# Re-pipelining the sample-attention loop (score matmuls issued a unit early, softmax exponentials as a separate step, key-transpose evacuation on one engine) and splitting the start-up parameter semaphore

A Trainium2 kernel in raw Bass, reviewed for correctness before it was run.

## The reference

~~~python
import functools
import jax, jax.numpy as jnp
from jax import lax
import numpy as np
D_MODEL = 1024
BATCH = 1
SEQ = 256
DEPTH = 1
DEC_BATCH = 8
DEC_SEQ = 8
PAST_LEN = 1024
PAGE_SIZE = 128
HEAD_DIM = 64
CONV_WIDTH = D_MODEL // 4
CONV_GROUPS = CONV_WIDTH // HEAD_DIM
FOX_HEADS = (3 * D_MODEL // 8) // HEAD_DIM
MOBA_HEADS = (3 * D_MODEL // 8) // HEAD_DIM
FOX_WIDTH = FOX_HEADS * HEAD_DIM
MOBA_WIDTH = MOBA_HEADS * HEAD_DIM
MIX_WIDTH = CONV_WIDTH + FOX_WIDTH + MOBA_WIDTH
SHORT_CONV_W = 3
FFN_CONV_W = 3
D_FF = 2816
MOBA_BLOCK = 256
MOBA_TOPK = 3
Q_BLOCK = 128
LN_EPS = 1e-5
DN_ALPHA = (2 * DEPTH) ** 0.25
DN_BETA = (8 * DEPTH) ** -0.25
ATTN_SCALE = HEAD_DIM ** -0.5
IN_SIZES = (CONV_WIDTH, CONV_WIDTH, CONV_WIDTH,
            FOX_WIDTH, FOX_WIDTH, FOX_WIDTH, FOX_HEADS,
            MOBA_WIDTH, MOBA_WIDTH, MOBA_WIDTH)
N_IN = sum(IN_SIZES)
kernel_name = "hymba_conv_fox_moba_decoder_step"
def layer_norm(x, g, b):
    xf = x.astype(jnp.float32)
    mu = jnp.mean(xf, axis=-1, keepdims=True)
    var = jnp.mean(jnp.square(xf - mu), axis=-1, keepdims=True)
    y = (xf - mu) * lax.rsqrt(var + LN_EPS) * g.astype(jnp.float32) + b.astype(jnp.float32)
    return y.astype(x.dtype)
def causal_dwconv(u, prev, w):
    width = w.shape[0]
    t = u.shape[1]
    ext = jnp.concatenate([prev.astype(u.dtype), u], axis=1)
    out = ext[:, 0:t] * w[0]
    for j in range(1, width):
        out = out + ext[:, j:j + t] * w[j]
    return out, ext[:, t:]
def split_cols(p):
    parts, off = [], 0
    for n in IN_SIZES:
        parts.append(p[..., off:off + n])
        off += n
    return parts
def gather_pages(pool, page_table):
    g = pool[page_table]
    return g.reshape((g.shape[0], g.shape[1] * g.shape[2]) + g.shape[3:])
def alibi_slopes(n_heads):
    return jnp.asarray(2.0 ** (-8.0 * np.arange(1, n_heads + 1) / n_heads), jnp.float32)
def fox_logits(q, k, fq, fk, tq, sk):
    s = jnp.einsum("bqhd,bshd->bhqs", q, k).astype(jnp.float32) * ATTN_SCALE
    s = s + jnp.transpose(fq, (0, 2, 1))[:, :, :, None] - jnp.transpose(fk, (0, 2, 1))[:, :, None, :]
    return jnp.where(sk[None, :] <= tq[:, None], s, -jnp.inf)
def fox_prompt(q, k, v, logf):
    g, t, h, d = q.shape
    cum = jnp.cumsum(logf.astype(jnp.float32), axis=1)
    pos = jnp.arange(t)
    def one_block(i):
        st = i * Q_BLOCK
        qb = lax.dynamic_slice_in_dim(q, st, Q_BLOCK, axis=1)
        fb = lax.dynamic_slice_in_dim(cum, st, Q_BLOCK, axis=1)
        s = fox_logits(qb, k, fb, cum, st + jnp.arange(Q_BLOCK), pos)
        p = jax.nn.softmax(s, axis=-1)
        return jnp.einsum("bhqs,bshd->bqhd", p.astype(v.dtype), v)
    out = lax.map(one_block, jnp.arange(t // Q_BLOCK))
    return jnp.transpose(out, (1, 0, 2, 3, 4)).reshape(g, t, h * d)
def fox_sample(q, k, v, logf, k_past, v_past, logf_past):
    g, t, h, d = q.shape
    p_len = k_past.shape[1]
    cum_p = jnp.cumsum(logf_past.astype(jnp.float32), axis=1)
    cum_n = cum_p[:, -1:] + jnp.cumsum(logf.astype(jnp.float32), axis=1)
    tq = p_len + jnp.arange(t)
    s_past = fox_logits(q, k_past.astype(q.dtype), cum_n, cum_p, tq, jnp.arange(p_len))
    s_new = fox_logits(q, k, cum_n, cum_n, tq, tq)
    p = jax.nn.softmax(jnp.concatenate([s_past, s_new], axis=-1), axis=-1).astype(v.dtype)
    out = (jnp.einsum("bhqs,bshd->bqhd", p[..., :p_len], v_past.astype(v.dtype))
           + jnp.einsum("bhqs,bshd->bqhd", p[..., p_len:], v))
    return out.reshape(g, t, h * d)
def moba_attend_seq(q, tq, k_seq, v_seq):
    l, h, d = k_seq.shape
    nb = l // MOBA_BLOCK
    kb = k_seq.reshape(nb, MOBA_BLOCK, h, d).transpose(2, 0, 1, 3)
    vb = v_seq.reshape(nb, MOBA_BLOCK, h, d).transpose(2, 0, 1, 3)
    means = jnp.mean(kb.astype(jnp.float32), axis=2)
    own = tq // MOBA_BLOCK
    gate = jnp.einsum("qhd,hnd->qhn", q.astype(jnp.float32), means)
    gate = jnp.where(jnp.arange(nb)[None, None, :] < own[:, None, None], gate, -jnp.inf)
    n_sel = min(MOBA_TOPK, nb)
    _, top = lax.top_k(gate, n_sel)
    tq_n = tq.shape[0]
    own_b = jnp.broadcast_to(own[:, None, None], (tq_n, h, 1)).astype(top.dtype)
    blocks = jnp.concatenate([top, own_b], axis=-1)
    sel_ok = jnp.arange(n_sel)[None, None, :] < own[:, None, None]
    ok = jnp.concatenate([jnp.broadcast_to(sel_ok, (tq_n, h, n_sel)),
                          jnp.ones((tq_n, h, 1), dtype=bool)], axis=-1)
    hidx = jnp.arange(h)[None, :, None]
    kg = kb[hidx, blocks]
    vg = vb[hidx, blocks]
    s = jnp.einsum("qhd,qhnkd->qhnk", q, kg).astype(jnp.float32) * ATTN_SCALE
    dist = tq[:, None, None, None] - (blocks[..., None] * MOBA_BLOCK + jnp.arange(MOBA_BLOCK))
    s = s - alibi_slopes(h)[None, :, None, None] * dist.astype(jnp.float32)
    s = jnp.where(ok[..., None] & (dist >= 0), s, -jnp.inf)
    p = jax.nn.softmax(s.reshape(tq_n, h, -1), axis=-1).reshape(s.shape)
    out = jnp.einsum("qhnk,qhnkd->qhd", p.astype(v_seq.dtype), vg)
    return out.reshape(tq_n, h * d)
def moba_prompt(q, k, v):
    g, t, h, d = q.shape
    lp = -(-t // MOBA_BLOCK) * MOBA_BLOCK
    pad = ((0, 0), (0, lp - t), (0, 0), (0, 0))
    kp, vp = jnp.pad(k, pad), jnp.pad(v, pad)
    nqb = t // Q_BLOCK
    qb = q.reshape(g * nqb, Q_BLOCK, h, d)
    seq_id = jnp.repeat(jnp.arange(g), nqb)
    start = jnp.tile(jnp.arange(nqb) * Q_BLOCK, g)
    def one_block(args):
        qi, si, st = args
        return moba_attend_seq(qi, st + jnp.arange(Q_BLOCK), kp[si], vp[si])
    out = lax.map(one_block, (qb, seq_id, start))
    return out.reshape(g, t, h * d)
def moba_sample(q, k, v, k_past, v_past):
    g, t, h, d = q.shape
    p_len = k_past.shape[1]
    total = p_len + t
    lp = -(-total // MOBA_BLOCK) * MOBA_BLOCK
    pad = ((0, 0), (0, lp - total), (0, 0), (0, 0))
    k_all = jnp.pad(jnp.concatenate([k_past.astype(k.dtype), k], axis=1), pad)
    v_all = jnp.pad(jnp.concatenate([v_past.astype(v.dtype), v], axis=1), pad)
    tq = p_len + jnp.arange(t)
    return jax.vmap(lambda qi, ki, vi: moba_attend_seq(qi, tq, ki, vi))(q, k_all, v_all)
def trunk_layer(x, c, conv_prev, ffn_prev, fox_fn, moba_fn,
                w_ada, b_ada, w_in, b_f, conv_w, w_o, ln1_g, ln1_b,
                w_up, ffn_conv_w, ffn_conv_b, w_down, ln2_g, ln2_b):
    g, t, _ = x.shape
    ada = jax.nn.silu(c) @ w_ada + b_ada
    sh_a, sc_a, gt_a, sh_f, sc_f, gt_f = [a[:, None, :] for a in jnp.split(ada, 6, axis=-1)]
    h = x * (1 + sc_a) + sh_a
    cb, cc, cx, fq, fk, fv, ff, mq, mk, mv = split_cols(h @ w_in)
    conv_out, conv_state = causal_dwconv(cc * cx, conv_prev, conv_w)
    y_conv = cb * conv_out
    def heads(a):
        return a.reshape(g, t, -1, HEAD_DIM)
    logf = jax.nn.log_sigmoid((ff + b_f).astype(jnp.float32))
    y_fox = fox_fn(heads(fq), heads(fk), heads(fv), logf)
    y_moba = moba_fn(heads(mq), heads(mk), heads(mv))
    mixed = jnp.concatenate([y_conv, y_fox.astype(x.dtype), y_moba.astype(x.dtype)], axis=-1) @ w_o
    x = layer_norm(DN_ALPHA * x + (1 + gt_a) * mixed, ln1_g, ln1_b)
    h = x * (1 + sc_f) + sh_f
    up, ffn_state = causal_dwconv(h @ w_up, ffn_prev, ffn_conv_w)
    gate, val = jnp.split(up + ffn_conv_b, 2, axis=-1)
    y_ffn = (jax.nn.silu(gate) * val) @ w_down
    x = layer_norm(DN_ALPHA * x + (1 + gt_f) * y_ffn, ln2_g, ln2_b)
    new_state = (heads(fk), heads(fv), logf.astype(x.dtype), heads(mk), heads(mv), conv_state, ffn_state)
    return x, new_state
def setup_inputs(seed: int = 0) -> dict:
    key = jax.random.key(seed)
    ks = jax.random.split(key, 32)
    n_pages = PAST_LEN // PAGE_SIZE
    n_used = DEC_BATCH * n_pages
    n_pool = n_used + max(1, n_used // 4)
    def nrm(k, shape, s=1.0):
        return s * jax.random.normal(k, shape, jnp.float32)
    x_prompt = nrm(ks[0], (BATCH, SEQ, D_MODEL))
    x_sample = nrm(ks[1], (DEC_BATCH, DEC_SEQ, D_MODEL))
    cache_fox_k = nrm(ks[2], (DEPTH, n_pool, PAGE_SIZE, FOX_HEADS, HEAD_DIM))
    cache_fox_v = nrm(ks[3], (DEPTH, n_pool, PAGE_SIZE, FOX_HEADS, HEAD_DIM))
    cache_fox_logf = jax.nn.log_sigmoid(3.0 + nrm(ks[4], (DEPTH, n_pool, PAGE_SIZE, FOX_HEADS)))
    cache_moba_k = nrm(ks[5], (DEPTH, n_pool, PAGE_SIZE, MOBA_HEADS, HEAD_DIM))
    cache_moba_v = nrm(ks[6], (DEPTH, n_pool, PAGE_SIZE, MOBA_HEADS, HEAD_DIM))
    state_conv = nrm(ks[7], (DEPTH, DEC_BATCH, SHORT_CONV_W - 1, CONV_WIDTH))
    state_ffn = nrm(ks[8], (DEPTH, DEC_BATCH, FFN_CONV_W - 1, 2 * D_FF))
    page_table = jax.random.permutation(ks[9], n_pool)[:n_used].reshape(DEC_BATCH, n_pages).astype(jnp.int32)
    c_prompt = nrm(ks[10], (BATCH, D_MODEL))
    c_sample = nrm(ks[11], (DEC_BATCH, D_MODEL))
    w_ada = nrm(ks[12], (DEPTH, D_MODEL, 6 * D_MODEL), 0.2 * D_MODEL ** -0.5)
    b_ada = nrm(ks[13], (DEPTH, 6 * D_MODEL), 0.02)
    w_in = nrm(ks[14], (DEPTH, D_MODEL, N_IN), D_MODEL ** -0.5)
    b_f = 3.0 + nrm(ks[15], (DEPTH, FOX_HEADS), 0.5)
    conv_w = nrm(ks[16], (DEPTH, SHORT_CONV_W, CONV_WIDTH), SHORT_CONV_W ** -0.5)
    w_o = nrm(ks[17], (DEPTH, MIX_WIDTH, D_MODEL), DN_BETA * MIX_WIDTH ** -0.5)
    ln1_g = 1.0 + nrm(ks[18], (DEPTH, D_MODEL), 0.05)
    ln1_b = nrm(ks[19], (DEPTH, D_MODEL), 0.02)
    w_up = nrm(ks[20], (DEPTH, D_MODEL, 2 * D_FF), D_MODEL ** -0.5)
    ffn_conv_w = nrm(ks[21], (DEPTH, FFN_CONV_W, 2 * D_FF), FFN_CONV_W ** -0.5)
    ffn_conv_b = nrm(ks[22], (DEPTH, 2 * D_FF), 0.02)
    w_down = nrm(ks[23], (DEPTH, D_FF, D_MODEL), DN_BETA * D_FF ** -0.5)
    ln2_g = 1.0 + nrm(ks[24], (DEPTH, D_MODEL), 0.05)
    ln2_b = nrm(ks[25], (DEPTH, D_MODEL), 0.02)
    return {"x_prompt": x_prompt, "x_sample": x_sample,
            "cache_fox_k": cache_fox_k, "cache_fox_v": cache_fox_v, "cache_fox_logf": cache_fox_logf,
            "cache_moba_k": cache_moba_k, "cache_moba_v": cache_moba_v,
            "state_conv": state_conv, "state_ffn": state_ffn, "page_table": page_table,
            "c_prompt": c_prompt, "c_sample": c_sample,
            "w_ada": w_ada, "b_ada": b_ada, "w_in": w_in, "b_f": b_f, "conv_w": conv_w, "w_o": w_o,
            "ln1_g": ln1_g, "ln1_b": ln1_b, "w_up": w_up, "ffn_conv_w": ffn_conv_w,
            "ffn_conv_b": ffn_conv_b, "w_down": w_down, "ln2_g": ln2_g, "ln2_b": ln2_b}
def reference(x_prompt, x_sample, cache_fox_k, cache_fox_v, cache_fox_logf, cache_moba_k, cache_moba_v,
              state_conv, state_ffn, page_table, c_prompt, c_sample,
              w_ada, b_ada, w_in, b_f, conv_w, w_o, ln1_g, ln1_b,
              w_up, ffn_conv_w, ffn_conv_b, w_down, ln2_g, ln2_b):
    xp, xs = x_prompt, x_sample
    states_p, states_s = [], []
    for l in range(DEPTH):
        params = (w_ada[l], b_ada[l], w_in[l], b_f[l], conv_w[l], w_o[l], ln1_g[l], ln1_b[l],
                  w_up[l], ffn_conv_w[l], ffn_conv_b[l], w_down[l], ln2_g[l], ln2_b[l])
        zc = jnp.zeros((xp.shape[0], SHORT_CONV_W - 1, CONV_WIDTH), xp.dtype)
        zf = jnp.zeros((xp.shape[0], FFN_CONV_W - 1, 2 * D_FF), xp.dtype)
        xp, st_p = trunk_layer(xp, c_prompt, zc, zf, fox_prompt, moba_prompt, *params)
        states_p.append(st_p)
        fox_fn = functools.partial(fox_sample,
                                   k_past=gather_pages(cache_fox_k[l], page_table),
                                   v_past=gather_pages(cache_fox_v[l], page_table),
                                   logf_past=gather_pages(cache_fox_logf[l], page_table))
        moba_fn = functools.partial(moba_sample,
                                    k_past=gather_pages(cache_moba_k[l], page_table),
                                    v_past=gather_pages(cache_moba_v[l], page_table))
        xs, st_s = trunk_layer(xs, c_sample, state_conv[l], state_ffn[l], fox_fn, moba_fn, *params)
        states_s.append(st_s)
    fk_p, fv_p, flf_p, mk_p, mv_p, conv_p, ffn_p = [jnp.stack([s[i] for s in states_p]) for i in range(7)]
    fk_s, fv_s, flf_s, mk_s, mv_s, conv_s, ffn_s = [jnp.stack([s[i] for s in states_s]) for i in range(7)]
    return (xp, xs, fk_p, fv_p, flf_p, mk_p, mv_p, conv_p, ffn_p,
            fk_s, fv_s, flf_s, mk_s, mv_s, conv_s, ffn_s)
_drawn_inputs = setup_inputs
def setup_inputs(seed=0):
    import zlib
    import numpy as np
    out = dict(_drawn_inputs(seed))
    spreads = {}
    factors = {'cache_fox_logf': 5.074, 'ln1_b': 2.693, 'ffn_conv_b': 6.814, 'ln2_b': 2.812}
    for name, (base, spread) in spreads.items():
        noise = np.random.default_rng([zlib.crc32(name.encode()), seed]).standard_normal(out[name].shape)
        drawn = base * np.exp(spread * noise) if base else spread * noise
        out[name] = __import__('jax').numpy.asarray(drawn.astype(out[name].dtype))
    for name, factor in factors.items():
        out[name] = (out[name] * factor).astype(out[name].dtype)
    return out
~~~

## The kernel before

This version passed the check below.

Parts that the change does not touch are left out, as marked.

~~~python
from contextlib import ExitStack
import numpy as np
import concourse.bass as bass
from concourse import mybir
ALU = mybir.AluOpType
ACT = mybir.ActivationFunctionType
AX = mybir.AxisListType
F32 = mybir.dt.float32
F32R = mybir.dt.float32r
I32 = mybir.dt.int32
P = 128
D = 1024
KC = D // P
TP = 256
NSEQ, TS = 8, 8
ROWS = TP + NSEQ * TS
HD = 64
NH = 6
NPAIR = NH // 2
WID = NH * HD
CONVW = 256
PAST, PAGE = 1024, 128
NPG = PAST // PAGE
BLK = 256
NBLK = PAST // BLK
DFF = 2816
FC = DFF // P
NIN = 3 * CONVW + 6 * WID + NH
EPS = 1e-5
ALPHA = 2.0 ** 0.25
SCALE = HD ** -0.5
NEG = -1.0e30
SLOPES = [float(np.float32(2.0 ** (-8.0 * (h + 1) / NH))) for h in range(NH)]
QR = 32
SR = NPAIR * QR
SLOT = 3 * 1024
NSLOT = 4
NUNIT = 3
EXT = TP + 2
XW = EXT + NSEQ * (TS + 2)
XO = XW - 2
C_ID, C_TRI, C_CM, C_MD, C_BT, C_END = np.cumsum([0, 128, 128, 256, 256, 64]).tolist()
T_AP, T_AN, T_MN, T_IX, T_END = np.cumsum([0, PAST, NSEQ * 64, NSEQ * 64, NBLK]).tolist()
# ... lines 44 to 46 left out
P_C = 3 * P
NPAR = 4 * P
TILES = [("ff", 3 * CONVW + 3 * WID, NH)]
# ... lines 50 to 52 left out
T_WO = len(TILES)
TILES += [("wo", P * j, P) for j in range(KC)]
T_UP = len(TILES)
for i in range(FC):
    TILES += [("gate", P * i, P), ("val", P * (FC + i), P)]
T_DN = len(TILES)
TILES += [("down", P * j, P) for j in range(KC)]
NT = len(TILES)
DN_PARTS = [(0, 8), (8, 16), (16, 22)]
# ... lines 62 to 66 left out
UNITS = make_units()
FIRST_UNIT = {t: n for n, (t, _, _) in reversed(list(enumerate(UNITS)))}
LAST_UNIT = {t: n for n, (t, _, _) in enumerate(UNITS)}
NU = 2 * NSEQ
NSTEP = 2 * NH * 2
ADA_EARLY = 6
# ... lines 73 to 83 left out
def make_schedule():
# ... lines 85 to 104 left out
    for t in range(T_WO):
# ... lines 106 to 120 left out
        while steps < want:
            s.append(("pscore", steps))
            if steps >= 1:
                s.append(("ptr", steps - 1))
            if steps >= 2:
                s.append(("ppv", steps - 2))
            steps += 1
    s += [("ptr", NSTEP - 1), ("ppv", NSTEP - 2), ("conv", 0), ("ppv", NSTEP - 1)]
    assert ada == 16 and steps == NSTEP
    s += [("kt", 0), ("qk", 0)]
    for u in range(NU):
        if u + 1 < NU:
            s.append(("kt", u + 1))
        s.append(("pv", u))
        if u + 1 < NU:
            s.append(("qk", u + 1))
        s.append(("ot", u))
    s.append(("mix", 0))
    for t in range(T_WO, T_UP):
        s += tile(t)
    s += [("norm", 0), ("h", 1)]
    for t in range(T_UP, T_DN):
        s += tile(t)
    s.append(("states", 0))
    for t in range(T_DN, NT):
        s += tile(t)
    s.append(("norm", 1))
    return s
SCHEDULE = make_schedule()
# ... lines 150 to 165 left out
LOADS = make_loads()
LOAD_AT = {key: n for n, key in enumerate(LOADS)}
EARLY_OUTS = 16 * 12
PIECES = {"k": NPG, "v": NPG, "up": 2, "x": 2}
# ... lines 170 to 172 left out
KEY_AT = {t: n for n, t in enumerate((4, 5, 6, 13, 14, 15))}
VAL_AT = {t: n for n, t in enumerate((7, 8, 9, 16, 17, 18))}
CV_T = 19
QK_TILES = (7, 16)
# ... lines 177 to 185 left out
def decoder_kernel(nc, io):
# ... lines 187 to 194 left out
    with ExitStack() as ctx:
        def sem(name):
            return ctx.enter_context(nc.semaphore(name))
        def sb(name, shape, dt=F32, where=ctx):
            return where.enter_context(nc.sbuf_tensor(name, shape, dt))
# ... lines 200 to 261 left out
        late.close()
        stage = k_row[:, :, :, :].rearrange("p a b c -> p (a b c)")
        st_par = stage[:, 0:4 * P].rearrange("p (i f) -> p i f", f=P)
        st_ffn = stage[:, 4 * P:10 * P].rearrange("p (i f) -> p i f", f=P)
        st_lf = stage[0:NSEQ * NPG, 10 * P:16 * P].rearrange("p (s h) -> p s h", h=NH)
        cs_r = ps_sb[0:36, 0, 0:P]
        uc_rows = uc[:, :, :, :].rearrange("p a b c -> p (a b c)")[:, 0:P]
        ps = ctx.enter_context(nc.psum_tensor("ps", [P, 8, 512], F32))
        slot_in = [sem(f"slot_in{i}") for i in range(NSLOT)]
        cst_in, tab_in, par_in, stf_in, misc_in, ptr_in, ptc_in, lf_in = (
            sem(n) for n in ("cst_in", "tab_in", "par_in", "stf_in", "misc_in", "ptr_in", "ptc_in", "lf_in"))
        out_done = sem("out_done")
        hi_ready, lo_ready = sem("hi_ready"), sem("lo_ready")
        unit_done = sem("unit_done")
        tile_free = sem("tile_free")
        act_tmp, act_hi, act_lo = sem("act_tmp"), sem("act_hi"), sem("act_lo")
        full34, free34, free56 = sem("full34"), sem("free34"), sem("free56")
        full7, free7 = sem("full7"), sem("free7")
        consts_set, pool_fence, silu_c, sct_ready, alibi_set = (
            sem(n) for n in ("consts_set", "pool_fence", "silu_c", "sct_ready", "alibi_set"))
        ada_mm, ar_ready, scaled, fr_act, fr_dve, lv_ready = (
            sem(n) for n in ("ada_mm", "ar_ready", "scaled", "fr_act", "fr_dve", "lv_ready"))
        logf_row, st_rows_ps, lvq_ready = sem("logf_row"), sem("st_rows_ps"), sem("lvq_ready")
        p_max, p_exp, p_norm, ptr_done, conv_state = (
            sem(n) for n in ("p_max", "p_exp", "p_norm", "ptr_done", "conv_state"))
        ppv_done = sem("ppv_done")
        kt_ps, kt_a, kt_d, qk_done, s_dve, s_max, s_exp = (
            sem(n) for n in ("kt_ps", "kt_a", "kt_d", "qk_done", "s_dve", "s_max", "s_exp"))
        pt_ps, pt_sb, pv_done, o_ready, ot_ps, ot_done = (
            sem(n) for n in ("pt_ps", "pt_sb", "pv_done", "o_ready", "ot_ps", "ot_done"))
        centred, squared, summed, std_ready, normed, affine = (
            sem(n) for n in ("centred", "squared", "summed", "std_ready", "normed", "affine"))
        prev_set, saved, conv0, conv_done, silu_done, hid_f, hid_h, hid_l, st_rows, y_rows = (
            sem(n) for n in ("prev_set", "saved", "conv0", "conv_done", "silu_done", "hid_f", "hid_h", "hid_l",
                             "st_rows", "y_rows"))
        dve_own, act_own = sem("dve_own"), sem("act_own")
        block = ctx.enter_context(nc.Block())
        def slot_of(key):
# ... lines 300 to 327 left out
        def _(sp):
            def freed(key):
                kind, i = key
                if kind == "x":
                    sp.wait_ge(full34, 4 + KC)
                elif kind == "ada":
                    sp.wait_ge(ada_mm, i + 1)
                elif kind == "k":
                    sp.wait_ge(kt_ps, 6 * (i + 1))
                elif kind == "v":
                    sp.wait_ge(pv_done, i + 1)
                else:
                    last = max(n for n, u in enumerate(UNITS) if load_of_tile(u[0]) == key)
                    sp.wait_ge(lo_ready, last + 1)
            sp.dma_start(cst[:, :], io["cst"]).then_inc(cst_in, 16)
            for n, key in enumerate(LOADS):
                kind, i = key
                s, got = n % NSLOT, slot_in[n % NSLOT]
                if n >= NSLOT:
                    freed(LOADS[n - NSLOT])
                dst = ring[:, s, :]
                if kind == "x":
                    xv = dst.rearrange("p (r d) -> p r d", d=D)
                    sp.dma_start(xv[:, 0:2, :], x_p).then_inc(got, 16)
                    sp.dma_start(xv[0:64, 2, :], x_s).then_inc(got, 16)
                elif kind == "ada":
                    sp.dma_start(dst.rearrange("p (k n) -> p k n", n=3 * P),
                                 w_ada[:, :, 3 * P * i:3 * P * (i + 1)]).then_inc(got, 16)
                elif kind == "in":
# ... lines 357 to 363 left out
                elif kind == "up":
                    two = dst[:, 0:2 * KC * P].rearrange("p (j k n) -> p j k n", j=2, n=P)
                    for j in range(2):
                        c0 = (i + FC * j) * P
                        sp.dma_start(two[:, j], w_up[:, :, c0:c0 + P]).then_inc(got, 16)
                elif kind == "down":
                    sp.dma_start(dst[:, 0:FC * P].rearrange("p (k n) -> p k n", n=P),
                                 w_down[:, :, P * i:P * (i + 1)]).then_inc(got, 16)
                else:
                    if key == ("k", 0):
                        sp.wait_ge(ptr_in, 16)
                    b, fox_moba = divmod(i, 2)
                    pool = pools[kind == "v"][fox_moba]
# ... lines 377 to 383 left out
        def _(pool):
            outs = 0
            def store(dst, src):
                nonlocal outs
                pool.dma_start(dst, src).then_inc(out_done, 16)
                outs += 16
            fence = 0
            def fenced(ins):
                nonlocal fence
                fence += 1
                ins.then_inc(pool_fence, 1)
            pool.wait_ge(ptc_in, 16)
            pool.indirect_dma_start(
                out=st_lf.rearrange("p s h -> p (s h)"), out_offset=None, in_=lf_pool,
                in_offset=bass.IndirectOffsetOnAxis(ap=pt_col[:, 0:1], axis=0)).then_inc(lf_in, 16)
            pool.memset(sct[:, :, :], 0.0).then_inc(consts_set, 1)
            pool.memset(ones[:, :], 1.0).then_inc(consts_set, 1)
            pool.memset(eps[:, :], EPS).then_inc(consts_set, 1)
            pool.memset(qz[:, :, :, :, :], 0.0).then_inc(consts_set, 1)
            pool.memset(qs[:, :, :, :, :], 0.0).then_inc(consts_set, 1)
            pool.wait_ge(cst_in, 16)
            for h in range(NH):
                pool.tensor_scalar(p_alibi[:, h, :], cst[:, C_MD:C_MD + TP], SLOPES[h], None,
                                   ALU.mult).then_inc(alibi_set, 1)
            for what, i in SCHEDULE:
# ... lines 409 to 431 left out
                elif what == "kt" and i % 2 == 0:
                    b = i // 2
                    if i == 0:
                        pool.wait_ge(lv_ready, 1)
                        pool.wait_ge(out_done, EARLY_OUTS)
                        pool.wait_ge(free7, NSTEP // 4)
                        pool.tensor_copy(lvnq[:, :, :], lvn[:, :].unsqueeze(2).to_broadcast([64, NH, TS]))
                    else:
                        pool.wait_ge(qk_done, i - 1)
                    pool.tensor_copy(
                        lvq[:, :, :, :], lv[:, :, NPG * b:NPG * (b + 1)].rearrange("p h j -> p j h").unsqueeze(3)
# ... lines 443 to 465 left out
                elif what == "norm" and i == 1:
# ... lines 467 to 469 left out
                    store(io["y_sample"].rearrange("b t d -> (b t) d"), y[0:64, 2, :])
            pool.wait_ge(out_done, outs)
        @block.tensor
        def _(pe):
# ... lines 474 to 485 left out
                return ps[:, 5 + (n56 - 1) % 2, :]
            def to_rows(src):
                bank = bank34()
                pe.transpose(bank[:, 0:P], src[:, 0:P], ident)
                pe.transpose(bank[:, P:2 * P], src[:, P:2 * P], ident)
                pe.transpose(bank[0:64, 2 * P:3 * P], src[:, 2 * P:ROWS], ident).then_inc(full34, 1)
            for what, i in SCHEDULE:
                if what == "setup":
                    pe.wait_ge(cst_in, 16)
                    pe.wait_ge(par_in, 16 * 12)
                    for j, rows in ((3, 9 * KC), (0, P_FB + 2 * FC), (1, 4 * FC), (2, 2 * FC + 6 + 32)):
                        if j == 3:
                            pe.wait_ge(silu_c, 1)
                        bank = bank34()
                        pe.transpose(bank[:, 0:rows], st_par[0:rows, j, :], ident[0:rows, 0:rows]).then_inc(full34, 1)
                    landed(pe, ("x", 0))
                    xv = ring[:, 0, :].rearrange("p (r d) -> p r d", d=D)
                    for k in range(KC):
                        bank = bank34()
                        pe.transpose(bank[:, 0:P], xv[:, 0, P * k:P * k + P], ident)
                        pe.transpose(bank[:, P:2 * P], xv[:, 1, P * k:P * k + P], ident)
                        pe.transpose(bank[:, 2 * P:ROWS], xv[0:64, 2, P * k:P * k + P],
                                     ident[0:64, 0:64]).then_inc(full34, 1)
                    pe.wait_ge(stf_in, 32)
                    for j in range(2):
                        bank = bank34()
# ... lines 512 to 514 left out
                        ins.then_inc(full34, 1)
                    pe.wait_ge(lf_in, 16)
                    bank = bank34()
                    for h in range(NH):
# ... lines 519 to 523 left out
                    pe.matmul(bank[0:1, 0:NH * 64], ones[:, 0:1], lv[:, :, :].rearrange("p h n -> p (h n)"),
                              start=True, stop=True).then_inc(full34, 1)
                elif what == "ada":
                    if i == 0:
# ... lines 528 to 596 left out
                elif what == "ppv":
# ... lines 598 to 601 left out
                    if i % 4 == 0 and i >= 4:
                        pe.wait_ge(free7, i // 4)
                    for c in range(qt + 1):
                        ins = pe.matmul(ps[64 * hh:64 * hh + 64, 7, P * qt:P * qt + P],
# ... lines 606 to 610 left out
                    bank = bank34()
                    pe.transpose(bank[0:36, 0:P], cs_t[:, :], ident).then_inc(full34, 1)
                elif what == "kt":
                    landed(pe, ("k", i))
                    pages = cache_slot("k", i)
                    if i == 0:
                        pe.wait_ge(free34, n34)
                    for p in range(NPAIR):
                        for half in range(2):
                            if 3 * i + p >= 1:
                                pe.wait_ge((kt_a, kt_d)[half], 3 * i + p)
                            for j in range(4):
                                ins = pe.transpose(ps[:, 3 + half, P * j:P * j + P],
                                                   pages[:, 4 * half + j, P * p:P * p + P], ident)
                            ins.then_inc(kt_ps, 1)
                elif what == "qk":
                    b, kind = divmod(i, 2)
                    pe.wait_ge(kt_a, 3 * (i + 1))
                    pe.wait_ge(kt_d, 3 * (i + 1))
                    if i == 0:
                        pe.wait_ge(tile_free, T_WO)
                    else:
                        pe.wait_ge(s_dve, i)
                        pe.wait_ge(s_exp, i)
                    if kind == 0:
                        pe.wait_ge(lvq_ready, b + 1)
                    for half in range(2):
                        for p in range(NPAIR):
                            pe.matmul(ps[QR * p:QR * p + QR, half, :], qs[:, kind, p, b, :],
                                      kt[:, p, 512 * half:512 * half + 512], start=True, stop=kind == 1)
                    for p in range(NPAIR):
                        ins = pe.matmul(ps[QR * p:QR * p + QR, 2, 0:64], qs[:, kind, p, b, :],
                                        kt_new[:, NPAIR * kind + p, TP:ROWS], start=True, stop=kind == 1)
                    if kind == 0:
                        for j in range(NPG):
                            for p in range(NPAIR):
                                pe.matmul(ps[QR * p:QR * p + 16, j // 4, P * (j % 4):P * (j % 4) + P],
                                          lvq[:, j, 2 * p:2 * p + 2, :].rearrange("p h q -> p (h q)"),
                                          tri, start=False, stop=j % 4 == 3)
                        for p in range(NPAIR):
                            ins = pe.matmul(ps[QR * p:QR * p + 16, 2, 0:64], lvnq[:, 2 * p:2 * p + 2, :].rearrange("p h q -> p (h q)"),
                                            cst[0:64, C_BT:C_BT + 64], start=False, stop=True)
                    ins.then_inc(qk_done, 1)
                elif what == "pv":
                    b, kind = divmod(i, 2)
                    pe.wait_ge(s_exp, i + 1)
                    if i == 0:
                        pe.wait_ge(free56, n56)
                        pe.wait_ge(free7, NSTEP // 4)
                    else:
                        pe.wait_ge(pt_sb, 2 * i)
# ... lines 662 to 687 left out
                elif what == "norm":
                    pe.wait_ge(centred, (KC + 1) * i + 1)
                    pe.matmul(ps[:, 3, 0:ROWS], ones[:, 0:P], zsum[:, :], start=True, stop=True).then_inc(summed, 1)
                    for k in range(KC):
                        pe.wait_ge(squared, KC * i + k + 1)
# ... lines 693 to 714 left out
        def _(act):
            own = 0
            def then(ins):
                nonlocal own
                own += 1
                ins.then_inc(act_own, 1)
                act.wait_ge(act_own, own)
            def hidden_hi(c):
                act.wait_ge(hid_f, c + 1)
                act.activation(hid_hi[:, c, :], hid[:, c % 2, :], ACT.Copy).then_inc(hid_h, 1)
            act.dma_start(st_par[0:KC, 3, :], io["c_prompt"].rearrange("b (k f) -> (b k) f", f=P)).then_inc(par_in, 16)
            act.dma_start(st_par[KC:9 * KC, 3, :], io["c_sample"].rearrange("b (k f) -> (b k) f", f=P)).then_inc(par_in, 16)
            act.dma_start(st_par[0:48, 0, :], io["b_ada"].rearrange("l (c f) -> (l c) f", f=P)).then_inc(par_in, 16)
            for name, at in (("ln1_g", P_G1), ("ln1_b", P_B1), ("ln2_g", P_G2), ("ln2_b", P_B2)):
                act.dma_start(st_par[at:at + KC, 0, :], io[name].rearrange("l (c f) -> (l c) f", f=P)).then_inc(par_in, 16)
            act.dma_start(st_par[P_FB:P_FB + 2 * FC, 0, :],
                          io["ffn_conv_b"].rearrange("l (c f) -> (l c) f", f=P)).then_inc(par_in, 16)
            taps = io["ffn_conv_w"].rearrange("l w (c f) -> (l w c) f", f=P)
            act.dma_start(st_par[0:4 * FC, 1, :], taps[0:4 * FC]).then_inc(par_in, 16)
            act.dma_start(st_par[0:2 * FC, 2, :], taps[4 * FC:6 * FC]).then_inc(par_in, 16)
            act.dma_start(st_par[2 * FC:2 * FC + 6, 2, :],
                          io["conv_w"].rearrange("l w (c f) -> (l w c) f", f=P)).then_inc(par_in, 16)
            act.dma_start(st_par[2 * FC + 6:2 * FC + 38, 2, :],
                          io["state_conv"].rearrange("l b t (c f) -> (l b t c) f", f=P)).then_inc(par_in, 16)
            pt = io["page_table"]
            act.dma_start(pt_col[:, :], pt.rearrange("b j -> (b j)").rearrange("(n a) -> n a", a=1)).then_inc(ptc_in, 16)
            act.dma_start(pt_row[:, :], pt.rearrange("b j -> (b j)").rearrange("(a n) -> a n", a=1)).then_inc(ptr_in, 16)
            act.dma_start(wff[:, :, :], w_in[:, :, TILES[0][1]:TILES[0][1] + NH]).then_inc(misc_in, 16)
            act.dma_start(bf_c[:, :], io["b_f"].rearrange("l h -> h l")).then_inc(misc_in, 16)
            stf = io["state_ffn"].rearrange("l b t (c f) -> (l b t c) f", f=P)
            act.dma_start(st_ffn[:, 0:5, :], stf[0:5 * P].rearrange("(i p) f -> p i f", p=P)).then_inc(stf_in, 16)
            act.dma_start(st_ffn[0:64, 5, :], stf[5 * P:]).then_inc(stf_in, 16)
            n56 = 0
            for what, i in SCHEDULE:
                if what == "setup":
                    act.wait_ge(par_in, 16 * 12)
                    act.activation(st_par[0:9 * KC, 3, :], st_par[0:9 * KC, 3, :], ACT.Silu).then_inc(silu_c, 1)
                elif what == "ada":
                    n56 += 1
                    act.wait_ge(ada_mm, i + 1)
                    if i >= 2:
                        act.wait_ge(full34, USE34[("adat", i - 2)])
                    act.activation(ar[:, i % 2, :], ps[:, 5 + (n56 - 1) % 2, 0:3 * P], ACT.Copy).then_inc(free56, 1)
                elif what == "h":
                    for k in range(KC):
                        act.wait_ge(act_tmp, KC * i + k + 1)
                        if k == 0 and i == 1:
                            act.wait_ge(unit_done, T_UP)
                        act.activation(a_hi[:, k, :], tmp[:, k % 2, :], ACT.Copy).then_inc(act_hi, 1)
                elif what == "mix":
                    act.wait_ge(unit_done, T_WO)
                    act.wait_ge(ot_done, NU)
                    for k in range(KC):
                        act.activation(a_hi[:, k, :], mix[:, k, :], ACT.Copy).then_inc(act_hi, 1)
                elif what == "split":
                    t, k0, nk = UNITS[i]
# ... lines 771 to 773 left out
                    else:
                        act.wait_ge(misc_in, 32)
                    if i >= NUNIT:
                        act.wait_ge(unit_done, i - NUNIT + 1)
                    act.activation(w_hi[:, i % NUNIT, 0:nk, 0:TILES[t][2]], raw_unit(i), ACT.Copy).then_inc(hi_ready, 1)
                elif what == "evac" and i < T_WO:
                    name = TILES[i][0]
# ... lines 781 to 793 left out
                    else:
                        dst = (kt_new[:, KEY_AT[i], :] if i in KEY_AT else vt[:, VAL_AT[i], :] if i in VAL_AT
                               else cv[:, i - CV_T, :])
                        act.activation(dst, src, ACT.Copy).then_inc(tile_free, 1)
                elif what == "forget":
                    act.wait_ge(tile_free, 1)
# ... lines 800 to 808 left out
                elif what == "ptr":
# ... lines 810 to 814 left out
                    act.activation(pp_t[:, i % 2, 0:n, :],
                                   ps[:, 5 + (n56 - 1) % 2, 0:P * n].rearrange("p (c n) -> p c n", n=P),
                                   ACT.Copy).then_inc(free56, 1)
                elif what == "kt":
                    if i == 0:
                        act.wait_ge(out_done, EARLY_OUTS)
                        act.wait_ge(free7, NSTEP // 4)
                        act.wait_ge(free34, USE34[("conv", 0)])
                        act.dma_start(tab[:, :], io["tab"]).then_inc(tab_in, 16)
                    else:
                        act.wait_ge(qk_done, i)
                    for p in range(NPAIR):
                        act.wait_ge(kt_ps, 6 * i + 2 * p + 1)
                        act.activation(kt[:, p, 0:512], ps[:, 3, :], ACT.Copy).then_inc(kt_a, 1)
                elif what == "qk":
                    b, kind = divmod(i, 2)
                    act.wait_ge(s_max, i + 1)
                    if i >= 1:
                        act.wait_ge(pt_ps, 2 * i)
                    m = sm[:, i % 2, :]
                    if kind == 0:
                        act.activation(p_sb[:, 0:PAST].rearrange("p (a n) -> p a n", a=2), ps[0:SR, 0:2, :], ACT.Exp,
                                       bias=m[:, 0:1], scale=SCALE, accum_out=m[:, 8:9])
                        act.activation(p_sb[:, PAST:], sn_sb[:, :], ACT.Exp, bias=m[:, 0:1],
                                       accum_out=m[:, 9:10]).then_inc(s_exp, 1)
                    else:
                        for n in range(NBLK):
                            act.activation(p_sb[:, BLK * n:BLK * n + BLK], s_sb[:, BLK * n:BLK * n + BLK], ACT.Exp,
                                           bias=m[:, 4 + n:5 + n], accum_out=m[:, 8 + n:9 + n])
                        act.activation(p_sb[:, PAST:], sn_sb[:, :], ACT.Exp, bias=m[:, 0:1],
                                       accum_out=m[:, 8 + NBLK:9 + NBLK]).then_inc(s_exp, 1)
                elif what == "pv":
                    act.wait_ge(pt_ps, 2 * i + 1)
                    if i >= 1:
                        act.wait_ge(pv_done, i)
                    act.activation(p_t[:, 0:5, :], ps[:, 5, 0:5 * SR].rearrange("p (j n) -> p j n", n=SR),
                                   ACT.Copy).then_inc(pt_sb, 1)
                    act.wait_ge(pt_ps, 2 * i + 2)
                    act.activation(p_t[:, 5:NPG, :], ps[:, 6, 0:3 * SR].rearrange("p (j n) -> p j n", n=SR), ACT.Copy)
                    act.activation(p_t[0:64, NPG, :], ps[0:64, 6, 3 * SR:4 * SR], ACT.Copy).then_inc(pt_sb, 1)
                elif what == "norm":
                    g, b = (P_G1, P_B1) if i == 0 else (P_G2, P_B2)
# ... lines 857 to 868 left out
                elif what == "evac" and T_UP <= i < T_DN:
# ... lines 870 to 881 left out
                    act.activation(u[:, 2:EXT], ps[:, i % 3, 0:TP], ACT.Copy)
                    act.activation(seq_cols(u)[:, :, 2:], sample(ps[:, i % 3, :]), ACT.Copy).then_inc(tile_free, 1)
                    act.wait_ge(tile_free, i + 1)
                    act.wait_ge(prev_set, k + 1)
# ... lines 886 to 895 left out
        def _(dve):
            own = 0
            n34 = 0
            def then(ins):
                nonlocal own
                own += 1
# ... lines 902 to 933 left out
            for what, i in SCHEDULE:
# ... lines 935 to 968 left out
                elif what == "adat":
                    bank = full()
                    src = bank[:, 0:3 * P].rearrange("p (m g r) -> p m r g", g=4, r=QR)[:, :, 0:9, :]
                    dve.tensor_reduce(ada[:, 3 * i:3 * i + 3, :], src, AX.X, ALU.add).then_inc(free34, 1)
                    dve.wait_ge(free34, n34)
                    b = par[:, P_ADA + 3 * i:P_ADA + 3 * i + 3].unsqueeze(2).to_broadcast([P, 3, 9])
                    then(dve.tensor_tensor(ada[:, 3 * i:3 * i + 3, :], ada[:, 3 * i:3 * i + 3, :], b, ALU.add))
                elif what == "h":
                    shift, scale = (0, 8) if i == 0 else (24, 32)
                    for k in range(KC + 1):
                        if k < KC:
# ... lines 980 to 987 left out
                            dve.tensor_tensor(
                                t, t, ada[:, shift + k, 1:9].unsqueeze(2).to_broadcast([P, NSEQ, TS]),
                                ALU.add).then_inc(act_tmp, 1)
                        if k >= 1:
                            n = 2 * KC * i + k
# ... lines 993 to 1028 left out
                elif what == "pscore":
# ... lines 1030 to 1038 left out
                    dve.scalar_tensor_tensor(out=s, in0=bank[:, TP - n:TP], scalar=SCALE, in1=add,
                                             op0=ALU.mult, op1=ALU.add).then_inc(free34, 1)
                    dve.wait_ge(free34, n34)
                    dve.tensor_reduce(pm[:, i % 2, 0:1], s, AX.X, ALU.max, negate=True).then_inc(p_max, 1)
                elif what == "ptr":
                    n = P * (i % 2 + 1)
# ... lines 1045 to 1048 left out
                elif what == "ppv":
                    if i % 4 == 3:
                        c = 2 + i // 4
                        dve.wait_ge(ppv_done, i + 1)
                        dve.tensor_copy(mix[:, c, 0:TP], ps[:, 7, 0:TP]).then_inc(free7, 1)
                elif what == "conv":
                    dve.wait_ge(tile_free, T_WO)
                    work = vt[:, :, :].rearrange("p a n -> p (a n)")
                    for c in range(2):
# ... lines 1058 to 1069 left out
                        if c == 1:
                            ins.then_inc(conv_state, 1)
                        then(dve.tensor_scalar(o, e[:, 2:XW], taps[2], None, ALU.mult))
                        for j in (1, 0):
                            then(dve.scalar_tensor_tensor(out=o, in0=e[:, j:j + XO], scalar=taps[j], in1=o,
                                                          op0=ALU.mult, op1=ALU.add))
                        dve.tensor_tensor(mix[:, c, 0:TP], cb[:, 0:TP], o[:, 0:TP], ALU.mult)
                        then(dve.tensor_tensor(sample(mix[:, c, :]), sample(cb), seq_cols(full_o)[:, :, 0:TS], ALU.mult))
                    bank = full()
                    dve.tensor_copy(cs_r, bank[0:36, 0:P]).then_inc(free34, 1)
                elif what == "kt":
                    if i == 0:
                        dve.wait_ge(out_done, EARLY_OUTS)
                        dve.wait_ge(free7, NSTEP // 4)
                    else:
                        dve.wait_ge(qk_done, i)
                    for p in range(NPAIR):
                        dve.wait_ge(kt_ps, 6 * i + 2 * p + 2)
                        dve.tensor_copy(kt[:, p, 512:1024], ps[:, 4, :]).then_inc(kt_d, 1)
                elif what == "qk":
                    b, kind = divmod(i, 2)
                    m = sm[:, i % 2, :]
                    dve.wait_ge(qk_done, i + 1)
                    if i == 0:
                        dve.wait_ge(tab_in, 16)
                    if i >= 1:
                        dve.wait_ge(s_exp, i)
                    past, new = ps[0:SR, 0:2, :], ps[0:SR, 2, 0:64]
                    t0 = (T_AN if kind else T_MN) + 64 * b
                    dve.scalar_tensor_tensor(out=sn_sb[:, :], in0=new, scalar=SCALE, in1=tab[:, t0:t0 + 64],
                                             op0=ALU.mult, op1=ALU.add)
                    if kind == 0:
                        then(dve.tensor_reduce(m[:, 1:2], past, AX.XY, ALU.max, negate=True))
                        ins = dve.tensor_reduce(m[:, 2:3], sn_sb[:, :], AX.X, ALU.max, negate=True)
                        ins.then_inc(s_dve, 1)
                        dve.wait_ge(s_dve, i + 1)
                        dve.scalar_tensor_tensor(out=m[:, 0:1], in0=m[:, 1:2], scalar=SCALE, in1=m[:, 2:3],
                                                 op0=ALU.mult, op1=ALU.min).then_inc(s_max, 1)
                    else:
                        sv = s_sb[:, :].rearrange("p (a n) -> p a n", a=2)
                        dve.scalar_tensor_tensor(out=sv, in0=past, scalar=SCALE,
                                                 in1=tab[:, T_AP:T_AP + PAST].rearrange("p (a n) -> p a n", a=2),
                                                 op0=ALU.mult, op1=ALU.add)
                        then(dve.tensor_reduce(m[:, 16:20].rearrange("p (a n) -> p a n", a=2),
                                               past.rearrange("p a (c n) -> p a c n", n=BLK), AX.X, ALU.add))
                        dve.tensor_reduce(m[:, 12:16], s_sb[:, :].rearrange("p (c n) -> p c n", n=BLK), AX.X, ALU.max)
                        then(dve.tensor_reduce(m[:, 20:21], m[:, 16:20], AX.X, ALU.min))
                        then(dve.scalar_tensor_tensor(out=m[:, 24:28], in0=m[:, 16:20], scalar=m[:, 20:21],
                                                      in1=tab[:, T_IX:T_IX + NBLK], op0=ALU.is_equal, op1=ALU.mult))
                        then(dve.tensor_reduce(m[:, 21:22], m[:, 24:28], AX.X, ALU.max))
                        then(dve.tensor_scalar(m[:, 24:28], m[:, 24:28], m[:, 21:22], NEG, ALU.is_equal, ALU.mult))
                        then(dve.tensor_tensor(m[:, 12:16], m[:, 12:16], m[:, 24:28], ALU.add))
                        dve.tensor_reduce(m[:, 1:2], m[:, 12:16], AX.X, ALU.max, negate=True)
                        ins = dve.tensor_reduce(m[:, 2:3], sn_sb[:, :], AX.X, ALU.max, negate=True)
                        ins.then_inc(s_dve, 1)
                        dve.wait_ge(s_dve, i + 1)
                        then(dve.tensor_tensor(m[:, 0:1], m[:, 1:2], m[:, 2:3], ALU.min))
                        dve.tensor_scalar(m[:, 4:8], m[:, 24:28], m[:, 0:1], None, ALU.add).then_inc(s_max, 1)
                elif what == "pv":
                    b, kind = divmod(i, 2)
                    m = sm[:, i % 2, :]
                    dve.wait_ge(s_exp, i + 1)
                    then(dve.tensor_reduce(m[:, 28:29], m[:, 8:10] if kind == 0 else m[:, 8:9 + NBLK], AX.X, ALU.add))
                    then(dve.reciprocal(m[:, 29:30], m[:, 28:29]))
                    dve.wait_ge(pv_done, i + 1)
                    if i >= 1:
# ... lines 1136 to 1156 left out
                elif what == "norm":
                    s0 = (KC + 1) * i
                    dve.wait_ge(summed, s0 + 1)
                    for k in range(KC):
                        dve.scalar_tensor_tensor(out=xt[:, k, :], in0=ps[:, 3, 0:ROWS], scalar=-1.0 / D,
                                                 in1=xt[:, k, :], op0=ALU.mult, op1=ALU.add).then_inc(centred, 1)
                    dve.wait_ge(std_ready, i + 1)
                    then(dve.reciprocal(zsum[:, :], zsum[:, :]))
# ... lines 1165 to 1172 left out
                elif what == "evac":
# ... lines 1174 to 1184 left out
                    dve.scalar_tensor_tensor(out=o, in0=u[:, 0:XO], scalar=par[:, P_F0 + c:P_F0 + c + 1],
                                             in1=o, op0=ALU.mult, op1=ALU.add).then_inc(conv_done, 1)
                    if w == 1:
                        dve.wait_ge(conv_done, k + 1)
# ... lines 1189 to 1206 left out
INS = ["x_prompt", "x_sample", "cache_fox_k", "cache_fox_v", "cache_fox_logf", "cache_moba_k", "cache_moba_v",
       "state_conv", "state_ffn", "page_table", "c_prompt", "c_sample", "w_ada", "b_ada", "w_in", "b_f", "conv_w",
       "w_o", "ln1_g", "ln1_b", "w_up", "ffn_conv_w", "ffn_conv_b", "w_down", "ln2_g", "ln2_b"]
OUTS = [("y_prompt", (1, TP, D)), ("y_sample", (NSEQ, TS, D))]
# ... lines 1211 to 1236 left out
def kernel(**inputs):
# ... lines 1238 to 1242 left out
    for name, a in given.items():
        arrays[f"in_{name}"] = a
        io[name] = nc.dram_tensor(f"in_{name}", a.shape, mybir.dt.from_np(a.dtype), kind="ExternalInput").ap()
    for name, shape in OUTS:
        io[name] = nc.dram_tensor(f"out_{name}", shape, F32, kind="ExternalOutput").ap()
# ... lines 1248 to 1251 left out
~~~

## The change

The sample-attention loop is reordered so that the score matmuls of unit u+1 are issued before the value phase of unit u, with the exponentials as their own `exp` step. All transposed-key evacuation moves to the Scalar engine behind one counter, `kt_sb`, which frees the Vector engine for softmax work. For the MoBA units `s_dve` now fires once the scores have left PSUM, so the next score matmuls can start earlier. At start-up, the conditioning vectors get their own semaphore, so SiLU and the first transposes need not wait for every parameter load.

~~~diff
--- before.py
+++ after.py
@@ -126,15 +126,17 @@
                 s.append(("ppv", steps - 2))
             steps += 1
     s += [("ptr", NSTEP - 1), ("ppv", NSTEP - 2), ("conv", 0), ("ppv", NSTEP - 1)]
     assert ada == 16 and steps == NSTEP
-    s += [("kt", 0), ("qk", 0)]
+    s += [("kt", 0), ("qk", 0), ("kt", 1), ("exp", 0)]
     for u in range(NU):
         if u + 1 < NU:
-            s.append(("kt", u + 1))
+            s.append(("qk", u + 1))
         s.append(("pv", u))
+        if u + 2 < NU:
+            s.append(("kt", u + 2))
         if u + 1 < NU:
-            s.append(("qk", u + 1))
+            s.append(("exp", u + 1))
         s.append(("ot", u))
     s.append(("mix", 0))
     for t in range(T_WO, T_UP):
         s += tile(t)
@@ -267,10 +269,10 @@
         cs_r = ps_sb[0:36, 0, 0:P]
         uc_rows = uc[:, :, :, :].rearrange("p a b c -> p (a b c)")[:, 0:P]
         ps = ctx.enter_context(nc.psum_tensor("ps", [P, 8, 512], F32))
         slot_in = [sem(f"slot_in{i}") for i in range(NSLOT)]
-        cst_in, tab_in, par_in, stf_in, misc_in, ptr_in, ptc_in, lf_in = (
-            sem(n) for n in ("cst_in", "tab_in", "par_in", "stf_in", "misc_in", "ptr_in", "ptc_in", "lf_in"))
+        cst_in, c_in, tab_in, par_in, stf_in, misc_in, ptr_in, ptc_in, lf_in = (
+            sem(n) for n in ("cst_in", "c_in", "tab_in", "par_in", "stf_in", "misc_in", "ptr_in", "ptc_in", "lf_in"))
         out_done = sem("out_done")
         hi_ready, lo_ready = sem("hi_ready"), sem("lo_ready")
         unit_done = sem("unit_done")
         tile_free = sem("tile_free")
@@ -284,10 +286,10 @@
         logf_row, st_rows_ps, lvq_ready = sem("logf_row"), sem("st_rows_ps"), sem("lvq_ready")
         p_max, p_exp, p_norm, ptr_done, conv_state = (
             sem(n) for n in ("p_max", "p_exp", "p_norm", "ptr_done", "conv_state"))
         ppv_done = sem("ppv_done")
-        kt_ps, kt_a, kt_d, qk_done, s_dve, s_max, s_exp = (
-            sem(n) for n in ("kt_ps", "kt_a", "kt_d", "qk_done", "s_dve", "s_max", "s_exp"))
+        kt_ps, kt_sb, qk_done, s_dve, s_max, s_exp = (
+            sem(n) for n in ("kt_ps", "kt_sb", "qk_done", "s_dve", "s_max", "s_exp"))
         pt_ps, pt_sb, pv_done, o_ready, ot_ps, ot_done = (
             sem(n) for n in ("pt_ps", "pt_sb", "pv_done", "o_ready", "ot_ps", "ot_done"))
         centred, squared, summed, std_ready, normed, affine = (
             sem(n) for n in ("centred", "squared", "summed", "std_ready", "normed", "affine"))
@@ -339,8 +341,9 @@
                 else:
                     last = max(n for n, u in enumerate(UNITS) if load_of_tile(u[0]) == key)
                     sp.wait_ge(lo_ready, last + 1)
             sp.dma_start(cst[:, :], io["cst"]).then_inc(cst_in, 16)
+            sp.wait_ge(c_in, 32)
             for n, key in enumerate(LOADS):
                 kind, i = key
                 s, got = n % NSLOT, slot_in[n % NSLOT]
                 if n >= NSLOT:
@@ -491,12 +494,13 @@
                 pe.transpose(bank[0:64, 2 * P:3 * P], src[:, 2 * P:ROWS], ident).then_inc(full34, 1)
             for what, i in SCHEDULE:
                 if what == "setup":
                     pe.wait_ge(cst_in, 16)
-                    pe.wait_ge(par_in, 16 * 12)
                     for j, rows in ((3, 9 * KC), (0, P_FB + 2 * FC), (1, 4 * FC), (2, 2 * FC + 6 + 32)):
                         if j == 3:
                             pe.wait_ge(silu_c, 1)
+                        else:
+                            pe.wait_ge(par_in, 16 * 10)
                         bank = bank34()
                         pe.transpose(bank[:, 0:rows], st_par[0:rows, j, :], ident[0:rows, 0:rows]).then_inc(full34, 1)
                     landed(pe, ("x", 0))
                     xv = ring[:, 0, :].rearrange("p (r d) -> p r d", d=D)
@@ -616,23 +620,24 @@
                     if i == 0:
                         pe.wait_ge(free34, n34)
                     for p in range(NPAIR):
                         for half in range(2):
-                            if 3 * i + p >= 1:
-                                pe.wait_ge((kt_a, kt_d)[half], 3 * i + p)
+                            n = 6 * i + 2 * p + half
+                            if n >= 2:
+                                pe.wait_ge(kt_sb, n - 1)
                             for j in range(4):
                                 ins = pe.transpose(ps[:, 3 + half, P * j:P * j + P],
                                                    pages[:, 4 * half + j, P * p:P * p + P], ident)
                             ins.then_inc(kt_ps, 1)
                 elif what == "qk":
                     b, kind = divmod(i, 2)
-                    pe.wait_ge(kt_a, 3 * (i + 1))
-                    pe.wait_ge(kt_d, 3 * (i + 1))
+                    pe.wait_ge(kt_sb, 6 * (i + 1))
                     if i == 0:
                         pe.wait_ge(tile_free, T_WO)
                     else:
                         pe.wait_ge(s_dve, i)
-                        pe.wait_ge(s_exp, i)
+                        if kind == 1:
+                            pe.wait_ge(s_exp, i)
                     if kind == 0:
                         pe.wait_ge(lvq_ready, b + 1)
                     for half in range(2):
                         for p in range(NPAIR):
@@ -721,10 +726,10 @@
                 act.wait_ge(act_own, own)
             def hidden_hi(c):
                 act.wait_ge(hid_f, c + 1)
                 act.activation(hid_hi[:, c, :], hid[:, c % 2, :], ACT.Copy).then_inc(hid_h, 1)
-            act.dma_start(st_par[0:KC, 3, :], io["c_prompt"].rearrange("b (k f) -> (b k) f", f=P)).then_inc(par_in, 16)
-            act.dma_start(st_par[KC:9 * KC, 3, :], io["c_sample"].rearrange("b (k f) -> (b k) f", f=P)).then_inc(par_in, 16)
+            act.dma_start(st_par[0:KC, 3, :], io["c_prompt"].rearrange("b (k f) -> (b k) f", f=P)).then_inc(c_in, 16)
+            act.dma_start(st_par[KC:9 * KC, 3, :], io["c_sample"].rearrange("b (k f) -> (b k) f", f=P)).then_inc(c_in, 16)
             act.dma_start(st_par[0:48, 0, :], io["b_ada"].rearrange("l (c f) -> (l c) f", f=P)).then_inc(par_in, 16)
             for name, at in (("ln1_g", P_G1), ("ln1_b", P_B1), ("ln2_g", P_G2), ("ln2_b", P_B2)):
                 act.dma_start(st_par[at:at + KC, 0, :], io[name].rearrange("l (c f) -> (l c) f", f=P)).then_inc(par_in, 16)
             act.dma_start(st_par[P_FB:P_FB + 2 * FC, 0, :],
@@ -746,9 +751,9 @@
             act.dma_start(st_ffn[0:64, 5, :], stf[5 * P:]).then_inc(stf_in, 16)
             n56 = 0
             for what, i in SCHEDULE:
                 if what == "setup":
-                    act.wait_ge(par_in, 16 * 12)
+                    act.wait_ge(c_in, 32)
                     act.activation(st_par[0:9 * KC, 3, :], st_par[0:9 * KC, 3, :], ACT.Silu).then_inc(silu_c, 1)
                 elif what == "ada":
                     n56 += 1
                     act.wait_ge(ada_mm, i + 1)
@@ -823,11 +828,13 @@
                         act.dma_start(tab[:, :], io["tab"]).then_inc(tab_in, 16)
                     else:
                         act.wait_ge(qk_done, i)
                     for p in range(NPAIR):
-                        act.wait_ge(kt_ps, 6 * i + 2 * p + 1)
-                        act.activation(kt[:, p, 0:512], ps[:, 3, :], ACT.Copy).then_inc(kt_a, 1)
-                elif what == "qk":
+                        for half in range(2):
+                            act.wait_ge(kt_ps, 6 * i + 2 * p + half + 1)
+                            act.activation(kt[:, p, 512 * half:512 * (half + 1)], ps[:, 3 + half, :],
+                                           ACT.Copy).then_inc(kt_sb, 1)
+                elif what == "exp":
                     b, kind = divmod(i, 2)
                     act.wait_ge(s_max, i + 1)
                     if i >= 1:
                         act.wait_ge(pt_ps, 2 * i)
@@ -1076,17 +1083,11 @@
                         dve.tensor_tensor(mix[:, c, 0:TP], cb[:, 0:TP], o[:, 0:TP], ALU.mult)
                         then(dve.tensor_tensor(sample(mix[:, c, :]), sample(cb), seq_cols(full_o)[:, :, 0:TS], ALU.mult))
                     bank = full()
                     dve.tensor_copy(cs_r, bank[0:36, 0:P]).then_inc(free34, 1)
-                elif what == "kt":
-                    if i == 0:
-                        dve.wait_ge(out_done, EARLY_OUTS)
-                        dve.wait_ge(free7, NSTEP // 4)
-                    else:
-                        dve.wait_ge(qk_done, i)
-                    for p in range(NPAIR):
-                        dve.wait_ge(kt_ps, 6 * i + 2 * p + 2)
-                        dve.tensor_copy(kt[:, p, 512:1024], ps[:, 4, :]).then_inc(kt_d, 1)
+                elif what == "kt" and i == 0:
+                    dve.wait_ge(out_done, EARLY_OUTS)
+                    dve.wait_ge(free7, NSTEP // 4)
                 elif what == "qk":
                     b, kind = divmod(i, 2)
                     m = sm[:, i % 2, :]
                     dve.wait_ge(qk_done, i + 1)
@@ -1109,21 +1110,21 @@
                         sv = s_sb[:, :].rearrange("p (a n) -> p a n", a=2)
                         dve.scalar_tensor_tensor(out=sv, in0=past, scalar=SCALE,
                                                  in1=tab[:, T_AP:T_AP + PAST].rearrange("p (a n) -> p a n", a=2),
                                                  op0=ALU.mult, op1=ALU.add)
-                        then(dve.tensor_reduce(m[:, 16:20].rearrange("p (a n) -> p a n", a=2),
-                                               past.rearrange("p a (c n) -> p a c n", n=BLK), AX.X, ALU.add))
+                        dve.tensor_reduce(m[:, 16:20].rearrange("p (a n) -> p a n", a=2),
+                                          past.rearrange("p a (c n) -> p a c n", n=BLK), AX.X,
+                                          ALU.add).then_inc(s_dve, 1)
+                        dve.wait_ge(s_dve, i + 1)
                         dve.tensor_reduce(m[:, 12:16], s_sb[:, :].rearrange("p (c n) -> p c n", n=BLK), AX.X, ALU.max)
                         then(dve.tensor_reduce(m[:, 20:21], m[:, 16:20], AX.X, ALU.min))
                         then(dve.scalar_tensor_tensor(out=m[:, 24:28], in0=m[:, 16:20], scalar=m[:, 20:21],
                                                       in1=tab[:, T_IX:T_IX + NBLK], op0=ALU.is_equal, op1=ALU.mult))
                         then(dve.tensor_reduce(m[:, 21:22], m[:, 24:28], AX.X, ALU.max))
                         then(dve.tensor_scalar(m[:, 24:28], m[:, 24:28], m[:, 21:22], NEG, ALU.is_equal, ALU.mult))
                         then(dve.tensor_tensor(m[:, 12:16], m[:, 12:16], m[:, 24:28], ALU.add))
                         dve.tensor_reduce(m[:, 1:2], m[:, 12:16], AX.X, ALU.max, negate=True)
-                        ins = dve.tensor_reduce(m[:, 2:3], sn_sb[:, :], AX.X, ALU.max, negate=True)
-                        ins.then_inc(s_dve, 1)
-                        dve.wait_ge(s_dve, i + 1)
+                        then(dve.tensor_reduce(m[:, 2:3], sn_sb[:, :], AX.X, ALU.max, negate=True))
                         then(dve.tensor_tensor(m[:, 0:1], m[:, 1:2], m[:, 2:3], ALU.min))
                         dve.tensor_scalar(m[:, 4:8], m[:, 24:28], m[:, 0:1], None, ALU.add).then_inc(s_max, 1)
                 elif what == "pv":
                     b, kind = divmod(i, 2)
~~~

## The check

The check is the build for the chip, then a run in the instruction-level simulator with its race detector on. The run must end, and the outputs must be finite and agree with the reference within bounds. The ways it can end:

A. it passes
B. a data race: two accesses to the same memory (SBUF, PSUM or DRAM) that nothing orders, a PSUM bank conflict among them
C. a semaphore race: a wait that different increments can meet, or an increment or clear that is not ordered with a wait and can change what the wait sees
D. deadlock or hang: instructions wait on each other for ever, whether the build finds the cycle, the simulator stops, or the run times out
E. NaN or inf turns up in an output or on the way
F. wrong values: finite, but they differ from the reference by more than the check allows
G. a read of memory that was never written or still holds another tile's data, or an access out of bounds
H. the build refuses the kernel: no space, an operand or instruction that the hardware rules do not allow, or a check of the builder such as low-precision accumulation
I. the chip stops the program with an error

## The review, before the run

**Step order.** The new order is kt0, qk0, kt1, exp0. Each u then runs qk(u+1), pv(u), kt(u+2), exp(u+1), ot(u). The guards give kt 0..15, qk 0..15 and exp 0..15, each once. The relative order of kt and pv stays k0, k1, v0, k2, v1, so ring consumption is unchanged.

**Banks 3 and 4.** Transfer n = 6i+2p+half writes bank 3+half, last used by n-2. PE waits `kt_sb` n-1, which means 0..n-2 have been evacuated. ACT waits `kt_ps` 6i+2p+half+1 and increments in the same order. qk(i) waits `kt_sb` 6(i+1), the whole unit.

**kt in SBUF (single copy).** ACT kt(i) waits `qk_done` i, so qk(i-1) has read it. For i = 0, ACT now also writes the half that DVE wrote. ACT already waits `out_done`, `free7` = 6 and the conv `free34`. The last `free7` comes from ppv(23), after conv on DVE, so ACT follows all earlier DVE work.

**Banks 0 to 2.**
- A kind 1 qk follows kind 0, whose exponential reads `ps[0:SR, 0:2, :]` directly. PE keeps the `s_exp` wait there.
- A kind 0 qk follows kind 1, whose exponential reads only `s_sb` and `sn_sb`. The moved `s_dve` increment sits on the reduction of `past`, the last PSUM read. The two earlier `scalar_tensor_tensor` reads precede it on the in-order engine. The old code already relied on this for `new`.

**DVE hazards in kind 1.** `wait_ge(s_dve, i + 1)` after the reduction covers `m[16:20]` and `s_sb`. The later `m[2:3]` reduction is now in `then`, so the following minimum is ordered. `s_dve` still rises once per unit.

**Other buffers.**
- `sm` has two copies. DVE runs qk(u+1) before pv(u), on the other parity; qk(u+2) comes after pv(u).
- `sn_sb` and `s_sb` are rewritten only after `s_exp` i.
- `p_sb` is rewritten only after `pt_ps` 2i.
- `p_t` is guarded by `pv_done`.
- `lvq` is refilled after `qk_done` i-1, which covers its reader qk(i-2).

**Deadlock.**
- PE qk(u+1) needs ACT kt(u+1), plus exp(u) when kind is 1. Both precede ACT pv(u).
- DVE qk(u+1) needs `qk_done` u+2 and `s_exp` u+1, neither of which depends on pv(u).
- ACT kt(u+2) needs PE kt(u+2), which follows PE pv(u). That needs ACT pv(u), which is earlier on ACT.
- PE ot(u) needs DVE pv(u), which is reachable.
- For ring loads, away from the first and last units, k(j+2) reuses the slot of k(j), and v(j) that of v(j-2). Both are freed earlier.

No cycle appears.

**Start-up.** `c_in` gets two DMAs = 32. `par_in` keeps 1 + 4 + 1 + 2 + 1 + 1 = 10 DMAs = 160, matching `16 * 10`. The j = 3 transpose waits `silu_c`, which follows `c_in`. SiLU touches only column block 3, disjoint from loads still in flight. The added SP wait depends on unguarded ACT DMAs.

**Numerics.** The arithmetic is the same. The upper key half now uses the ACT Copy that the lower half already used.

**Least trust: ot against pv.** DVE kt(u+2) used to follow DVE ot(u), and PE kt(u+2) waited on `kt_d`. That implicitly ordered the ot(u) PSUM read before PE pv(u+1), and this ordering is gone. The kt and qk waits shown never mention `ot_done`, so ot is unlikely to use banks 0-4; 5-7 remain. If it shares a bank and quadrant with pv, an explicit wait that covers the ot(u) read, such as one on `ot_done`, is now essential, since the Trainium skill's PSUM page makes a shared bank and quadrant a collision even at disjoint columns. The PE lines after `pe.wait_ge(pt_sb, 2 * i)` are not shown. `ot_done` exists and is counted per unit, and `o_ready` and `ot_ps` form an explicit handshake, so such a wait is likely. pv's own output is safe if ot(u) waits `o_ready`, because ot(u) precedes pv(u+1) on PE.

Chances: A 82%, B 9%, C 1%, D 3%, E 1%, F 2%, G 1%, H 1%, I 0%.

Forecast: A

## The result

The version passed the check.

## Why

The run passed. For almost every place the change touches, the printed lines show what keeps it in order. Each slip named below is reasoned from the code and was not run.

**Score banks 0 to 2.** This is the riskiest edit, because `if kind == 1: pe.wait_ge(s_exp, i)` drops a wait for even units.
- An odd unit follows a kind 0 unit, whose exponential reads `ps[0:SR, 0:2, :]`. The `s_exp` wait is still there for it.
- An even unit follows a kind 1 unit, whose exponentials take their scores from `s_sb` and `sn_sb` and read nothing from PSUM. Only the Vector engine's PSUM reads remain to be guarded.
- Those reads are two `scalar_tensor_tensor` instructions and then the `ALU.add` reduction of `past`. `s_dve` now fires on the reduction, which is the last of the three.

Dropping `s_exp` for both kinds would have let matmuls write banks still being read. Moving the increment up to the `sv` instruction would have left the reduction of `past` outside what `s_dve` covers.

**The count of `s_dve`.** It rises once per unit, because the old increment on `m[:, 2:3]` became a `then(...)`. Had both stayed, kind 1 units would count two. After units 0, 1 and 2 the count would be 1 + 2 + 1 = 4. `qk(4)` waits for `s_dve` 4, so that wait could pass before the Vector engine had read unit 3's scores. PE `ot(2)` stands before `qk(4)`, and DVE `pv(2)` stands after DVE `qk(3)`, so a wait of `ot(2)` on DVE `pv(2)` might still hold `qk(4)` back; the lines of `ot` are not printed.

**Key-transpose banks 3 and 4.** Transfer n = 6i + 2p + half reuses the bank of transfer n-2. `pe.wait_ge(kt_sb, n - 1)` means that transfers 0 to n-2 have been copied out, and ACT copies in the order of n. A wait one lower would have been a race.

**The single `kt` buffer.** `act.wait_ge(qk_done, i)` holds the copy of unit i until `qk(i-1)` has read `kt`. `pe.wait_ge(kt_sb, 6 * (i + 1))` holds `qk(i)` until all six copies have landed.

**Step order.** `qk(u+1)` stands before `kt(u+2)` on PE, so the `qk_done` value that ACT needs comes from an earlier PE step. Had `kt(u+2)` stood first, its third transfer would wait for `kt_sb`. ACT would be stopped at `qk_done` u+2, and the `qk` that supplies it would stand later on PE. That would be a deadlock.

**Statistics and probabilities.** DVE `qk(u+1)` uses the other half of `sm` from `pv(u)`. `dve.wait_ge(s_exp, i)` protects `sn_sb` and `s_sb`. `act.wait_ge(pt_ps, 2 * i)` protects `p_sb`.

**Start-up.** Two loads moved to `c_in`, which reaches 32. Ten stay on `par_in`, which reaches 160 and matches `16 * 10`. A wait left at `16 * 12` would never be met. SiLU works in column block 3, apart from the blocks still being loaded.

**What is not settled.** In the old order, PE `kt(u+2)` waited on `kt_d`, and DVE `kt(u+2)` came after any DVE work in `ot(u)`. That tied `ot(u)` to PE `pv(u+1)`. No printed line replaces the tie. The pass says that no conflict was found there. It does not say whether an `ot_done` wait or separate banks is the reason.

## On a chip

No chip run is shown, and whether the new order is faster was not measured. The orderings argued here are semaphore waits in the code, together with each engine's program order, and do not depend on timing. The unseen `ot`/`pv` pairing should be confirmed for a chip, since the Trainium skill's PSUM page says two engines on one bank and quadrant at the same time raise an error and can return wrong data even at different columns.

## The review in hindsight

The forecast was right. The deciding step was to treat the two directions of the dropped wait separately: "A kind 0 qk follows kind 1, whose exponential reads only `s_sb` and `sn_sb`". The review then checked that the moved increment "sits on the reduction of `past`, the last PSUM read". Together with the count of one `s_dve` per unit, this closed the edit most likely to race.

Naming `ot` against `pv` as the place of least trust was sound. An ordering that had come for free from DVE `kt` did vanish, and the printed lines do not show what stands in for it.

One small flaw is that "k(j+2) reuses the slot of k(j), and v(j) that of v(j-2)" is stated as fact, while the load order comes from `make_loads`, whose body is left out. The firmer point was the review's earlier one, that the relative order of `kt` and `pv` steps is the same as before.

## What to carry to other kernels

When a wait is dropped for one parity of a loop, list for each parity every engine that reads the buffer, and check that a remaining wait covers the last read of each. When an increment is moved, confirm that the old one is gone, so that the count per trip stays the same. When work moves from one engine to another, look for orderings that held only because both steps shared an engine queue. Guard PSUM by bank and quadrant, as the Trainium skill's PSUM page advises.
